# Output projection of the mixer: which row tiles use the seven-product scheme, and how the residual pages are loaded and recycled around it

A Trainium2 kernel in Tile, reviewed for correctness before it was run.

## The reference

~~~python
import jax, jax.numpy as jnp
from jax import lax
D_MODEL = 1024
BATCH = 1
SEQ = 1024
DEPTH = 1
N_ATTN_HEADS = 8
HEAD_DIM = 64
ATTN_WIDTH = N_ATTN_HEADS * HEAD_DIM
N_CONV_GROUPS = 8
CONV_GROUP_DIM = 64
CONV_WIDTH = N_CONV_GROUPS * CONV_GROUP_DIM
CONV_KSIZE = 3
D_FF = 2816
Q_BLOCK = 128
N_SUBLAYERS = 3
N_MOD = 3
EPS = 1e-6
FFN_RES_WEIGHT = 0.5
MIX_IN_WIDTH = 3 * CONV_WIDTH + 3 * ATTN_WIDTH + 2 * D_MODEL
kernel_name = "hybrid_shortconv_stickbreaking_macaron_block"
def rmsnorm(x, g):
    xf = x.astype(jnp.float32)
    inv = lax.rsqrt(jnp.mean(xf * xf, axis=-1, keepdims=True) + EPS)
    return (xf * inv).astype(x.dtype) * g
def modulate(x, shift, scale):
    return x * (1 + scale[:, None, :]) + shift[:, None, :]
def swiglu(x, w_gu, w_down):
    g, u = jnp.split(x @ w_gu, 2, axis=-1)
    return (jax.nn.silu(g) * u) @ w_down
def short_conv(b_gate, c_gate, xin, conv_w):
    v = c_gate * xin
    S = v.shape[1]
    vp = jnp.pad(v, ((0, 0), (CONV_KSIZE - 1, 0), (0, 0)))
    y = conv_w[0] * vp[:, 0:S, :]
    for k in range(1, CONV_KSIZE):
        y = y + conv_w[k] * vp[:, k:k + S, :]
    return b_gate * y
def stick_breaking_attention(q, k, v):
    S = q.shape[2]
    scale = HEAD_DIM ** -0.5
    qf = q.astype(jnp.float32)
    kf = k.astype(jnp.float32)
    vf = v.astype(jnp.float32)
    outs = []
    for i in range(S // Q_BLOCK):
        start = i * Q_BLOCK
        end = start + Q_BLOCK
        q_blk = qf[:, :, start:end, :]
        k_c = kf[:, :, :end, :]
        v_c = vf[:, :, :end, :]
        z = jnp.einsum('bhqd,bhkd->bhqk', q_blk, k_c) * scale
        t_pos = start + jnp.arange(Q_BLOCK)
        s_pos = jnp.arange(end)
        valid = s_pos[None, :] < t_pos[:, None]
        sp = jnp.where(valid, jax.nn.softplus(z), 0.0)
        rem = lax.cumsum(sp, axis=3, reverse=True) - sp
        log_a = jax.nn.log_sigmoid(z) - rem
        a = jnp.where(valid, jnp.exp(log_a), 0.0)
        outs.append(jnp.einsum('bhqk,bhkd->bhqd', a, v_c))
    return jnp.concatenate(outs, axis=2).astype(q.dtype)
def mixer(u, w_mix_in, b_merge, conv_w, w_conv_out, w_attn_out, w_out):
    B, S, _ = u.shape
    proj = u @ w_mix_in
    idx = [CONV_WIDTH, 2 * CONV_WIDTH, 3 * CONV_WIDTH,
           3 * CONV_WIDTH + ATTN_WIDTH, 3 * CONV_WIDTH + 2 * ATTN_WIDTH,
           3 * CONV_WIDTH + 3 * ATTN_WIDTH, 3 * CONV_WIDTH + 3 * ATTN_WIDTH + D_MODEL]
    cb, cc, cx, q, k, v, ga, gb = jnp.split(proj, idx, axis=-1)
    ya = short_conv(cb, cc, cx, conv_w) @ w_conv_out
    def heads(t):
        return t.reshape(B, S, N_ATTN_HEADS, HEAD_DIM).transpose(0, 2, 1, 3)
    o = stick_breaking_attention(heads(q), heads(k), heads(v))
    o = o.transpose(0, 2, 1, 3).reshape(B, S, ATTN_WIDTH)
    yb = o @ w_attn_out
    merged = jax.nn.sigmoid(ga + b_merge[0]) * ya + jax.nn.sigmoid(gb + b_merge[1]) * yb
    return merged @ w_out
def setup_inputs(seed: int = 0) -> dict:
    key = jax.random.key(seed)
    ks = jax.random.split(key, 24)
    f32 = jnp.float32
    L, D = DEPTH, D_MODEL
    def nrm(k, shape, s):
        return jax.random.normal(k, shape, f32) * s
    return {
        "x": nrm(ks[0], (BATCH, SEQ, D), 1.0),
        "c": nrm(ks[1], (BATCH, D), 1.0),
        "w_ada": nrm(ks[2], (L, D, N_SUBLAYERS * N_MOD * D), 0.5 * D ** -0.5),
        "b_ada": nrm(ks[3], (L, N_SUBLAYERS * N_MOD * D), 0.02),
        "norm1_g": 1.0 + nrm(ks[4], (L, D), 0.02),
        "ffn1_w_gu": nrm(ks[5], (L, D, 2 * D_FF), D ** -0.5),
        "ffn1_w_down": nrm(ks[6], (L, D_FF, D), D_FF ** -0.5),
        "norm2_g": 1.0 + nrm(ks[7], (L, D), 0.02),
        "w_mix_in": nrm(ks[8], (L, D, MIX_IN_WIDTH), D ** -0.5),
        "b_merge": nrm(ks[9], (L, 2, D), 0.02),
        "conv_w": nrm(ks[10], (L, CONV_KSIZE, CONV_WIDTH), CONV_KSIZE ** -0.5),
        "w_conv_out": nrm(ks[11], (L, CONV_WIDTH, D), CONV_WIDTH ** -0.5),
        "w_attn_out": nrm(ks[12], (L, ATTN_WIDTH, D), ATTN_WIDTH ** -0.5),
        "w_out": nrm(ks[13], (L, D, D), D ** -0.5),
        "norm3_g": 1.0 + nrm(ks[14], (L, D), 0.02),
        "ffn2_w_gu": nrm(ks[15], (L, D, 2 * D_FF), D ** -0.5),
        "ffn2_w_down": nrm(ks[16], (L, D_FF, D), D_FF ** -0.5),
        "final_g": 1.0 + nrm(ks[17], (D,), 0.02),
    }
def reference(x, c, w_ada, b_ada, norm1_g, ffn1_w_gu, ffn1_w_down, norm2_g,
              w_mix_in, b_merge, conv_w, w_conv_out, w_attn_out, w_out,
              norm3_g, ffn2_w_gu, ffn2_w_down, final_g):
    B = x.shape[0]
    c_act = jax.nn.silu(c)
    h = x
    for l in range(DEPTH):
        mod = (c_act @ w_ada[l] + b_ada[l]).reshape(B, N_SUBLAYERS, N_MOD, D_MODEL)
        u = modulate(rmsnorm(h, norm1_g[l]), mod[:, 0, 0], mod[:, 0, 1])
        h = h + FFN_RES_WEIGHT * mod[:, 0, 2][:, None, :] * swiglu(u, ffn1_w_gu[l], ffn1_w_down[l])
        u = modulate(rmsnorm(h, norm2_g[l]), mod[:, 1, 0], mod[:, 1, 1])
        y = mixer(u, w_mix_in[l], b_merge[l], conv_w[l], w_conv_out[l], w_attn_out[l], w_out[l])
        h = h + mod[:, 1, 2][:, None, :] * y
        u = modulate(rmsnorm(h, norm3_g[l]), mod[:, 2, 0], mod[:, 2, 1])
        h = h + FFN_RES_WEIGHT * mod[:, 2, 2][:, None, :] * swiglu(u, ffn2_w_gu[l], ffn2_w_down[l])
    return rmsnorm(h, final_g)
_drawn_inputs = setup_inputs
def setup_inputs(seed=0):
    import zlib
    import numpy as np
    out = dict(_drawn_inputs(seed))
    spreads = {}
    factors = {'norm1_g': 8.0,
     'norm2_g': 7.217,
     'b_merge': 8.0,
     'norm3_g': 64.0,
     'final_g': 8.093,
     'w_attn_out': 3.04}
    for name, (base, spread) in spreads.items():
        noise = np.random.default_rng([zlib.crc32(name.encode()), seed]).standard_normal(out[name].shape)
        drawn = base * np.exp(spread * noise) if base else spread * noise
        out[name] = __import__('jax').numpy.asarray(drawn.astype(out[name].dtype))
    for name, factor in factors.items():
        out[name] = (out[name] * factor).astype(out[name].dtype)
    return out
~~~

## The kernel before

This version passed the check below.

Parts that the change does not touch are left out, as marked.

~~~python
from contextlib import ExitStack
import concourse.bass as bass
import concourse.tile as tile
from concourse import mybir
from concourse._compat import with_exitstack
F32 = mybir.dt.float32
F32R = mybir.dt.float32r
AF = mybir.ActivationFunctionType
ALU = mybir.AluOpType
P = 128
T = 1024
D = 1024
KT = D // P
HALF = 512
NF = 22
NH = 8
EPS = 1e-6
C_BADA, C_N1, C_N2, C_N3, C_FG, C_BM, C_CW, C_END = 0, 72, 80, 88, 96, 104, 120, 132
BANKS = {"za": 3, "fb": 2, "dn": 2, "st": 1}
PAGES = {"R": 8, "U": 16, "H": 8, "X": 4, "WR": 3, "WS": 7}
BLOCKS = ("B11", "B21", "T2", "T1", "T3", "B22", "T4")
SLOT = {"B11": 0, "B21": 1, "B22": 2, "T1": 3, "T2": 4, "T3": 5, "T4": 6}
PAIRS = [(f, f + 1) for f in range(2, NF, 2)]
GROUPS_DN = ((0, 1, 2, 3), (4, 5, 6), (7, 8, 9))
GROUPS = (((0, 3), (1, 2)), ((4,), (5,), (6,), (7,)))
LAG = 2
LEAD = 0.2
CHUNK = 4
PRE = 6
FILL0 = 0.9
FILL = 0.74
GLAG = 8
LASTO = 4
LASTC = (512, 768, 1024)
PEST = 4
XK = 6
LNEXP = "natural_log_exp_and_others"
def hcols(h):
    return slice(h * HALF, (h + 1) * HALF)
@with_exitstack
def block_kernel(
    ctx: ExitStack,
    tc: tile.TileContext,
    xT: bass.AP,
    c_row: bass.AP,
    vecs: bass.AP,
    w_ada: bass.AP,
    w_gu1: bass.AP,
    w_dc1: bass.AP,
    w_ds1: bass.AP,
    w_mix: bass.AP,
    w_v: bass.AP,
    w_co: bass.AP,
    w_ao: bass.AP,
    w_o: bass.AP,
    w_gu2: bass.AP,
    w_dc2: bass.AP,
    w_ds2: bass.AP,
    outT: bass.AP,
):
    nc = tc.nc
    dma = nc.sync.dma_start
    act = nc.scalar.activation
    cp = ctx.enter_context(tc.tile_pool(name="cp", bufs=1))
    big = ctx.enter_context(tc.tile_pool(name="big", bufs=8))
    tp = ctx.enter_context(tc.tile_pool(name="tp", bufs=2))
    ps = ctx.enter_context(tc.tile_pool(name="ps", bufs=1, space=bass.MemoryType.PSUM))
    dram = ctx.enter_context(tc.tile_pool(name="dram", bufs=1, space=bass.MemoryType.DRAM))
    def page(tag, name, dt=F32):
        return big.tile([P, T], dt, tag=tag, bufs=PAGES[tag], name=name)
    def bank(tag, name):
        return ps.tile([P, HALF], F32, tag=tag, bufs=BANKS[tag], name=name)
    def tmp(tag, name, dt=F32):
        return tp.tile([P, HALF], dt, tag=tag, bufs=2, name=name)
    def split(raw, name, tag="WS", lo=nc.vector, behind=None):
        wh = page(tag, f"{name}h", F32R)
        wl = page(tag, f"{name}l", F32R)
        with tc.issue_after(behind) if behind else ExitStack():
            nc.scalar.copy(out=wh, in_=raw)
            lo.tensor_tensor(out=wl, in0=raw, in1=wh.bitcast(F32), op=ALU.subtract)
        return wh, wl
    def load_split(src, name, tag="WS"):
        raw = page("WR", f"{name}r")
        dma(out=raw, in_=src)
        return split(raw, name, tag)
    def halves(pg, w=HALF):
        return pg[:, :w], pg[:, w:2 * w]
    def put_split(hi, lo, src):
        nc.scalar.copy(out=hi, in_=src)
        nc.vector.tensor_tensor(out=lo, in0=src, in1=hi.bitcast(F32), op=ALU.subtract)
    class Whole:
        def __init__(self, hi, lo):
            self.hi, self.lo = hi, lo
        def at(self, c):
            return self.hi[:, c], self.lo[:, c]
    class Halves:
        def __init__(self, tag, name):
            self.pages = [None, None]
            self.tag, self.name = tag, name
        def new(self, h):
            tag = self.tag[h] if isinstance(self.tag, tuple) else self.tag
            self.pages[h] = page(tag, f"{self.name}{h}", F32R)
            return halves(self.pages[h])
        def at(self, c):
            h, o = divmod(c.start, HALF)
            w = c.stop - c.start
            hi, lo = halves(self.pages[h])
            return hi[:, o:o + w], lo[:, o:o + w]
    def prod(out, terms, first=True, last=True, more=False):
        n = len(terms)
        for i, (l, r) in enumerate(terms):
            mm = nc.tensor.matmul(out, l, r, start=first and not more and i == 0, stop=last and i == n - 1,
                                  skip_group_check=more)
        return mm.ins
    def steps(out, ts):
        for i in range(0, len(ts), CHUNK):
            prod(out, ts[i:i + CHUNK], i == 0, i + CHUNK >= len(ts))
            yield
    def term(whl, idx, u, cols):
        hi, lo = whl
        uh, ul = u.at(cols)
        w = slice(idx * P, (idx + 1) * P)
        return [(hi[:, w], uh), (hi[:, w], ul), (lo[:, w], uh)]
    def terms(whl, idx, us, cols):
        return [t for kt, u in enumerate(us) for t in term(whl, idx + kt, u, cols)]
    act_last = {}
    def act_table(name, after):
        with tc.issue_after(after):
            return nc.scalar.preload_act_table_set(name).ins
    nc.scalar.preload_act_table(AF.Silu)
    R = []
    acc = page("WS", "acc_a")
    cb = page("WS", "cb")
    vec = cp.tile([P, C_END], F32, name="vec")
    crow = page("WS", "crow")[0:1, :]
    dma(out=crow, in_=c_row)
    for kt in range(KT):
        r = page("R", f"x{kt}")
        dma(out=r[:, :HALF], in_=xT[kt, :, :HALF])
        R.append(r)
    dma(out=vec, in_=vecs)
    ident = cp.tile([P, P], F32, name="ident")
    nc.gpsimd.memset(ident, 1.0)
    nc.gpsimd.affine_select(out=ident, in_=ident, pattern=[[-1, P]], compare_op=ALU.is_equal,
                            fill=0.0, base=0, channel_multiplier=1)
    mask1 = cp.tile([P, P], F32, name="mask1")
    nc.gpsimd.memset(mask1, 0.0)
    nc.gpsimd.affine_select(out=mask1, in_=mask1, pattern=[[-1, P]], compare_op=ALU.is_gt,
                            fill=1.0, base=0, channel_multiplier=1)
    onesd = cp.tile([P, P], F32, name="onesd")
    nc.gpsimd.memset(onesd, 1.0 / D)
    ones1 = cp.tile([1, P], F32, name="ones1")
    nc.gpsimd.memset(ones1, 1.0)
    epsb = cp.tile([P, 1], F32, name="epsb")
    nc.gpsimd.memset(epsb, EPS)
    mods = [cp.tile([P, KT], F32, name=f"mod{m}") for m in range(9)]
    def ada_block(m, nb, tag, behind=None):
        w = page(tag, f"wa{m}_{nb}")
        act_last["ada"] = dma(out=w, in_=w_ada[m * KT + nb]).ins
        with tc.issue_after(behind) if behind else ExitStack():
            nc.vector.scalar_tensor_tensor(out=w, in0=w, scalar=1.0, in1=cb, op0=ALU.mult, op1=ALU.mult,
                                           accum_out=mods[m][:, nb:nb + 1])
    def ada_bias(m, c=slice(0, KT)):
        nc.vector.tensor_add(out=mods[m][:, c], in0=mods[m][:, c],
                             in1=vec[:, C_BADA + 8 * m + c.start:C_BADA + 8 * m + c.stop])
    def scale_gain(a, m, gcol, c=slice(0, KT)):
        nc.vector.scalar_tensor_tensor(out=a[:, c], in0=mods[m][:, c], scalar=1.0,
                                       in1=vec[:, gcol + c.start:gcol + c.stop], op0=ALU.add, op1=ALU.mult)
    gain = [cp.tile([P, KT], F32, name=f"gain{s}") for s in range(3)]
    def ada(m, tag):
        for nb in range(KT):
            ada_block(m, nb, tag)
        ada_bias(m)
        if m % 3 == 1:
            scale_gain(gain[m // 3], m, (C_N1, C_N2, C_N3)[m // 3])
        if m in (2, 8):
            nc.vector.tensor_scalar_mul(out=mods[m], in0=mods[m], scalar1=0.5)
    def ssq(acc, kt, c, nm, add=nc.vector, first=0):
        if kt == first:
            act(out=acc[:, c], in_=R[kt][:, c], func=AF.Square)
        else:
            s = tmp("sg", f"sq{nm}")
            act_last["ssq"] = act(out=s, in_=R[kt][:, c], func=AF.Square).ins
            add.tensor_tensor(out=acc[:, c], in0=acc[:, c], in1=s, op=ALU.add)
    def mean(acc, c, nm):
        v = bank("st", f"nv{nm}")[:, :c.stop - c.start]
        prod(v, [(onesd, acc[:, c])])
        return v
    def rstd(v, nm, w=HALF):
        y = tmp("ot", f"ny{nm}")[:, :w]
        a = tmp("ah", f"na{nm}")[:, :w]
        if "lnexp" not in act_last or act_last["lnexp"][0] is not act_last["silu"]:
            act_last["lnexp"] = (act_last["silu"], act_table(LNEXP, act_last["silu"]))
        with tc.issue_after(act_last["lnexp"][1]):
            act(out=a, in_=v, func=AF.Ln, bias=epsb, scale=1.0)
            act_last["rstd"] = act(out=y, in_=a, func=AF.Exp, scale=-0.5).ins
        nc.vector.scalar_tensor_tensor(out=a, in0=v, scalar=EPS, in1=y, op0=ALU.add, op1=ALU.mult)
        nc.vector.scalar_tensor_tensor(out=a, in0=a, scalar=-0.5, in1=y, op0=ALU.mult, op1=ALU.mult)
        nc.vector.scalar_tensor_tensor(out=y, in0=a, scalar=1.5, in1=y, op0=ALU.add, op1=ALU.mult)
        return y
    def modulate(dst, y, h, kt, a, b, lo_eng=None, behind=None):
        t = R[kt][:, hcols(h)]
        with tc.issue_after(behind) if behind else ExitStack():
            act_last["mod"] = nc.vector.scalar_tensor_tensor(out=t, in0=t, scalar=a[:, kt:kt + 1], in1=y,
                                                             op0=ALU.mult, op1=ALU.mult).ins
        hi, lo = dst.new(h)
        bias = b[:, kt:kt + 1]
        hi_ins = act(out=hi, in_=t, func=AF.Identity, bias=bias, scale=1.0).ins
        if lo_eng:
            act(out=t, in_=t, func=AF.Identity, bias=bias, scale=1.0)
            lo_eng.tensor_tensor(out=lo, in0=t, in1=hi.bitcast(F32), op=ALU.subtract)
        else:
            lo_ins = nc.vector.scalar_tensor_tensor(out=lo, in0=t, scalar=bias, in1=hi.bitcast(F32),
                                                    op0=ALU.add, op1=ALU.subtract).ins
            if h == 0 and kt == 1:
                act_last["hi"], act_last["lo"] = hi_ins, lo_ins
            return lo_ins
    def modulate_all(u, y, h, a, b):
        los = []
        for kt in range(KT):
            los.append(modulate(u[kt], y, h, kt, a, b, None, los[kt - 2] if kt >= 2 else None))
    def diff(eng, out, a, b):
        eng.tensor_tensor(out=out, in0=a, in1=b, op=ALU.subtract)
    def strassen(w1, w2, n, B, nm, sink):
        w = n * P
        (a11f, a12f), (a21f, a22f) = halves(w1, w), halves(w2, w)
        def part(name, src):
            hi, lo = halves(page("WS", f"{nm}{name}", F32R), w)
            put_split(hi, lo, src)
            return hi, lo
        a11 = part("a", a11f)
        s3f = tmp("al", f"{nm}s3")[:, :w]
        diff(nc.gpsimd, s3f, a11f, a21f)
        nc.gpsimd.tensor_tensor(out=a21f, in0=a21f, in1=a22f, op=ALU.add)
        diff(nc.gpsimd, a11f, a21f, a11f)
        a12 = part("d", a12f)
        s2 = part("b", a11f)
        diff(nc.gpsimd, a12f, a12f, a11f)
        s1 = part("e", a21f)
        s3 = part("c", s3f)
        s4 = part("g", a12f)
        a22 = part("f", a22f)
        def mm(b, a, block, more=False):
            hi, lo = a
            ts = []
            for k, (uh, ul) in enumerate(B[block]):
                c = slice(k * P, (k + 1) * P)
                ts += [(hi[:, c], uh), (hi[:, c], ul), (lo[:, c], uh)]
            prod(b, ts, more=more)
        def out(tag, b):
            t = tmp(tag, f"{nm}{tag}")
            nc.scalar.copy(out=t, in_=b)
            return t
        x, y, z = (bank(t, f"{nm}{t}") for t in ("za", "fb", "dn"))
        mm(x, a11, "B11")
        u1 = out("ot", x)
        mm(y, a12, "B21")
        sink("11", u1, y)
        mm(x, s2, "T2", True)
        u2 = out("ah", x)
        mm(z, s1, "T1")
        p5 = out("ot", z)
        mm(x, s3, "T3", True)
        sink("22", p5, x)
        mm(z, s4, "B22", True)
        sink("12", u2, z)
        mm(x, a22, "T4", True)
        sink("21", None, x)
    class Operand:
        def __init__(self, nm, tags, first=("U", "X")):
            self.nm, self.tags = nm, tags
            self.u = [Halves(first if kt < 4 else "U", f"{nm}u{kt}") for kt in range(KT)]
        def sums(self, b=None, hs=()):
            n = KT // 2
# ... lines 275 to 280 left out
            for j in range(n):
# ... lines 282 to 287 left out
                diff(nc.vector, f21, f21, f22)
                for k, f in (("T1", f11), ("T3", f12), ("T2", f22), ("T4", f21)):
                    self.f[k, j] = f
        def split(self, *blocks):
            for k in blocks:
                for j in range(KT // 2):
# ... lines 294 to 296 left out
    class Ffn:
        def __init__(self, w_gu, w_dc, w_ds, gate, nm, ring, tags):
            self.w_gu, self.w_dc, self.w_ds, self.gate, self.nm, self.ring = w_gu, w_dc, w_ds, gate, nm, ring
            self.tags = {"B11": "U", "T2": "U", "B21": "U", "T3": tags, "T1": tags, "T4": "X", "B22": "U"}
            self.op = Operand(nm, self.tags)
            self.u = self.op.u
            self.w = {}
            self.hc = dram.tile([4, P, T], F32, name=f"{nm}hc_d")
            self.hd = dram.tile([len(PAIRS), 7, P, HALF], F32, name=f"{nm}hd_d")
        def load(self, f, tag="WS"):
            n = self.nm
            self.w[f] = (load_split(self.w_gu[f], f"{n}g{f}", tag), load_split(self.w_gu[NF + f], f"{n}u{f}", tag))
        def glu(self, f, h, bg, bu):
            n = self.nm
# ... lines 311 to 335 left out
        def pair(self, p):
# ... lines 337 to 347 left out
            def up(i, a, b):
# ... lines 349 to 351 left out
                nc.vector.tensor_add(out=h[i], in0=a, in1=b)
                nc.gpsimd.tensor_tensor(out=h[i], in0=h[i], in1=g[i], op=ALU.mult)
            for o, sink in ((0, gate), (NF, up)):
                w = []
# ... lines 356 to 360 left out
        def down(self, src, done, keep=None, final=False):
            n = self.nm
            tags = dict(self.tags, T1="H", T3="H")
            off = 0
            for gi, ps_ in enumerate(GROUPS_DN):
                k = len(ps_)
                B = {}
# ... lines 368 to 374 left out
                for q in range(KT // 2):
# ... lines 376 to 383 left out
                    def sink(i, a, b):
# ... lines 385 to 387 left out
                        if a is None:
                            nc.vector.scalar_tensor_tensor(out=R[dt][:, c], in0=b, scalar=g, in1=R[dt][:, c],
                                                           op0=ALU.mult, op1=ALU.add)
                            return
                        t = tmp("sg" if i[0] == i[1] else "hf", f"{n}d{gi}{q}{i}")
                        nc.vector.tensor_add(out=t, in0=a, in1=b)
                        act(out=t, in_=t, func=AF.Identity, scale=g)
                        nc.vector.tensor_tensor(out=R[dt][:, c], in0=R[dt][:, c], in1=t, op=ALU.add)
                    strassen(*w, k, B, f"{n}d{gi}{q}", sink)
                off += 2 * k * P
            hs = [Halves("U", f"{n}hc{f}") for f in range(2)]
            wd = [load_split(self.w_dc[f], f"{n}dc{f}") for f in range(2)]
            for h in range(2):
                for f in range(2):
# ... lines 402 to 406 left out
            else:
                acc = page("WS", f"{n}acc")
            def tail(dt, c):
                ssq(acc, dt, c, f"{n}{dt}_{c.start}", nc.gpsimd)
            def tail_final(dt, c):
                i, first = divmod(dt, KT // 2)
                if first == 0:
                    act(out=sums[i][:, c], in_=R[dt][:, c], func=AF.Square)
                else:
                    q = page("H", f"{n}q{dt}_{c.start}")[:, :c.stop - c.start]
                    act(out=q, in_=R[dt][:, c], func=AF.Square)
                    (nc.gpsimd, nc.vector)[i].tensor_tensor(out=sums[i][:, c], in0=sums[i][:, c], in1=q,
                                                            op=ALU.add)
            spans = [hcols(0), hcols(1)]
            if final:
                spans[1:] = [slice(a, b) for a, b in zip(LASTC, LASTC[1:])]
            for h, c in enumerate(spans):
                for dt in range(KT):
                    b = bank(("dn", "fb")[dt % 2], f"{n}dn{dt}{h}")[:, :c.stop - c.start]
                    prod(b, [t for w, u in zip(wd, hs) for t in term(w, dt, u, c)])
                    nc.vector.scalar_tensor_tensor(out=R[dt][:, c], in0=b, scalar=self.gate[:, dt:dt + 1],
                                                   in1=R[dt][:, c], op0=ALU.mult, op1=ALU.add)
                    if keep is not None:
                        dma(out=keep[dt, :, c], in_=R[dt][:, c])
# ... lines 431 to 434 left out
                else:
                    v = mean(acc, c, f"{n}{h}")
                done(v, c)
    v0 = bank("st", "nva0")
# ... lines 439 to 442 left out
    for kt in range(PEST, KT):
        q = acc[:, :HALF] if kt == PEST else page("U", f"sqa{kt}0")[:, :HALF]
        act_last["ssq"] = act(out=q, in_=R[kt][:, :HALF], func=AF.Square).ins
        if kt > PEST:
            act_last["sum"] = nc.vector.tensor_tensor(out=acc[:, :HALF], in0=acc[:, :HALF], in1=q, op=ALU.add).ins
    prod(v0, [(onesd, acc[:, :HALF])], False, True)
    for h in range(2):
        b = bank("za", f"cb{h}")
        prod(b, [(ones1, crow[:, hcols(h)])])
        act_last["silu"] = act(out=cb[:, hcols(h)], in_=b, func=AF.Silu).ins
    with tc.issue_after(act_last["ssq"]):
        act_last["lnexp"] = (act_last["silu"], act_table(LNEXP, act_last["silu"]))
    with tc.high_priority(40):
# ... lines 456 to 462 left out
    for kt in range(KT):
# ... lines 464 to 468 left out
        if kt < 3:
            for k, first in (("g", 0), ("u", NF)):
                raws.append((k, page("WR", f"s{k}{kt}r")))
                dma(out=raws[-1][1], in_=w_gu1[first + kt])
        ada_bias(0, one)
        ada_bias(1, one)
        scale_gain(gain[0], 1, C_N1, one)
        modulate(u1[kt], ys[0], 0, kt, gain[0], mods[0], nc.gpsimd)
        for k, raw in raws:
            sw[k, kt] = split(raw, f"s{k}{kt}", "WS" if kt == 2 else "H", nc.vector if kt else nc.gpsimd,
                              act_last["mod"] if kt else act_last["rstd"])
        if kt == KT // 2:
            sw["g", 3] = load_split(w_gu1[3], "sg3", "U")
        if kt == XK:
            for k in range(KT):
                with tc.issue_after(act_last["ada"]):
                    dma(out=R[k][:, HALF:], in_=xT[k, :, HALF:])
                ssq(acc, k, hcols(1), f"a{k}1")
            with tc.high_priority(40):
                ys.append(rstd(mean(acc, hcols(1), "a1"), "a1"))
    sw["u", 3] = load_split(w_gu1[NF + 3], "su3", "U")
    modulate_all(u1, ys[1], 1, gain[0], mods[0])
    for kt in range(KT):
# ... lines 492 to 500 left out
    def final(v, c):
        w = c.stop - c.start
        y = rstd(v, f"fin{c.start}", w)
        for kt in range(0, KT, 2):
            fo = page("WS", f"fo{kt}_{c.start}")[:, :2 * w]
            for i in range(2):
                o = fo[:, i * w:(i + 1) * w]
                g = vec[:, C_FG + kt + i:C_FG + kt + i + 1]
                if kt == KT - 2 or kt == 2 and c.start == 0:
                    act(out=o, in_=R[kt + i][:, c], func=AF.Identity, scale=g)
                    nc.gpsimd.tensor_tensor(out=o, in0=o, in1=y, op=ALU.mult)
                else:
                    nc.vector.scalar_tensor_tensor(out=o, in0=R[kt + i][:, c], scalar=g, in1=y,
# ... lines 514 to 517 left out
            else:
                dma(out=outT[kt:kt + 2, :, c].rearrange("k p c -> p k c"),
                    in_=fo.rearrange("p (k c) -> p k c", k=2))
    m2 = Operand("b", {"T2": "U", "T3": "H", "T1": "H", "T4": "R"})
    u2 = m2.u
    def norm2(v, c):
# ... lines 524 to 526 left out
    with tc.issue_after(act_last["ada"]):
        for f, h in ((3, 1), (0, 1), (1, 1), (2, 1)):
            f1.gu(f, h)
            if (f, h) == (1, 1):
                f1.op.sums(mods[0], (1,))
                f1.op.split("T2", "T1", "T3")
        f1.op.split("T4")
        for p in range(1, len(PAIRS)):
            f1.pair(p)
# ... lines 536 to 542 left out
        res_d = dram.tile([KT, P, T], F32, name="res_d")
        f1.down(xT, norm2, res_d)
    g_d = [dram.tile([KT, P, T], F32, name=f"g{ab}_d") for ab in "ab"]
    o_d = dram.tile([4, P, T], F32, name="o_d")
    v_d = dram.tile([8, P, T], F32, name="v_d")
    qk_d = dram.tile([4, 2, 2, P, T], F32, name="qk_d")
    cv_d = dram.tile([4, P, T], F32, name="cv_d")
    wv = [load_split(w_v[0], "wv0", "WS")]
    with tc.issue_after(act_last["hi"]), tc.issue_after(act_last["lo"]):
        for i in range(1, 4):
            wv.append(load_split(w_v[i], f"wv{i}", "WS" if i < 3 else "H"))
    for q in range(2):
        js = range(4 * q, 4 * q + 4)
# ... lines 556 to 570 left out
        if q == 0:
            m2.sums(mods[3], (0, 1))
            m2.split("T2", "T1")
    m2.split("T3", "T4")
    def mix_pair(i1, i2, nm, sink):
        w = []
# ... lines 577 to 598 left out
    def conv(ft):
# ... lines 600 to 605 left out
        def sink_c(i, a, b):
# ... lines 607 to 611 left out
            sum_of(v, a, b)
            nc.gpsimd.tensor_tensor(out=v, in0=v, in1=xs[i], op=ALU.mult)
        def sink_b(i, a, b):
            f, v, h = block(i)
# ... lines 616 to 619 left out
            for d in range(3):
# ... lines 621 to 623 left out
                else:
                    s = d if h == 0 else 0
                    nc.vector.scalar_tensor_tensor(out=t[:, s:], in0=v[:, o + s - d:o + HALF - d], scalar=w,
                                                   in1=t[:, s:], op0=ALU.mult, op1=ALU.add)
            nc.gpsimd.tensor_tensor(out=y, in0=y, in1=t, op=ALU.mult)
            dma(out=cv_d[f, :, hcols(h)], in_=y)
        for first, sink in ((8, sink_x), (4, sink_c), (0, sink_b)):
            mix_pair(first + ft, first + ft + 1, f"cv{first}{ft}", sink)
    def sigmoid(**kw):
        act_last["silu"] = act(func=AF.Sigmoid, **kw).ins
# ... lines 634 to 638 left out
    V, Q, KA, KB = {}, {}, {}, {}
# ... lines 640 to 658 left out
    def gate_fill(which, n):
        nm = f"g{'ab'[which]}{n}"
        wg = load_split(w_mix[24 + 8 * which + n], f"w{nm}", "U")
        yield
        for h in range(2):
# ... lines 664 to 671 left out
    def ya_fill(n):
        if n == 0:
            for p in range(4):
                raw = page("WR", f"cr{p}")
                dma(out=raw, in_=cv_d[p])
                cv.append(Whole(*split(raw, f"c{p}", "U")))
        if n % 2 == 0:
            wco[0] = load_split(w_co[n // 2], f"wco{n}", "U")
        yield
        for h in range(2):
# ... lines 682 to 694 left out
    A = {}
    def rows(hd, idx):
        a = page("H" if idx[0] > 3 else "WS", f"a{hd}_{idx[0]}")
        r = page("WS", f"r{hd}_{idx[0]}")
        tot = 0
        for i in idx:
            W = P * (i + 1)
            A[hd, i] = (a, tot)
            for k0 in range(0, W, HALF):
# ... lines 704 to 710 left out
                if diag:
                    d = slice(tot + W - P, tot + W)
                    nc.vector.tensor_tensor(out=r[:, d], in0=r[:, d], in1=mask1, op=ALU.max)
                    nc.gpsimd.affine_select(out=a[:, d], in_=a[:, d], pattern=[[-1, P]], compare_op=ALU.is_gt,
                                            fill=0.0, base=0, channel_multiplier=1)
                    c = r[:, tot:tot + W][:, ::-1]
# ... lines 717 to 724 left out
        o = bank("st", f"o{hd}{hf}")
        def weights(j):
            i0 = max(4 * hf, j)
            c = slice((i0 - 4 * hf) * P, HALF)
            w = HALF - c.start
            tb = bank("dn", f"t{hd}{hf}{j}")
            for i in range(i0, 4 * hf + 4):
                a, off = A[hd, i]
                act_last['att'] = nc.tensor.transpose(tb[:, (i - 4 * hf) * P:(i - 4 * hf + 1) * P],
                                    a[:, off + j * P:off + (j + 1) * P], ident).ins
            ah = tmp("ah", f"ah{hd}{hf}{j}", F32R)
            al = tmp("al", f"al{hd}{hf}{j}", F32R)
            nc.scalar.copy(out=ah[:, :w], in_=tb[:, c])
            nc.vector.tensor_sub(out=al[:, :w], in0=tb[:, c], in1=ah[:, :w].bitcast(F32))
            return j, c, ah[:, :w], al[:, :w]
        def values(j, c, ah, al):
            v = V[hd][:, j * P:(j + 1) * P]
            nc.tensor.matmul(o[:, c], v, ah, start=(j == 0), stop=False)
            act_last['att'] = nc.tensor.matmul(o[:, c], v, al, start=False, stop=(j == nj - 1)).ins
        ready = []
        for j in range(nj):
            ready.append(weights(j))
            yield
            if j >= LAG:
                values(*ready.pop(0))
                yield
        while ready:
            values(*ready.pop(0))
            yield
        s = rows64[hd % 2]
        ot = tmp("ot", f"ot{hd}{hf}")
        nc.scalar.copy(out=ot[s], in_=o[64:128])
        nc.vector.tensor_add(out=ot[s], in0=ot[s], in1=o[0:64])
        dma(out=o_d[hd // 2, s, hcols(hf)], in_=ot[s])
    load_head(0)
    gates = chain(*(gate_fill(i // KT, i % KT) for i in range(2 * KT)), *(ya_fill(n) for n in range(KT)))
    for _ in range(PRE):
        step(gates)
    att = []
    last = None
    acc = 0.0
    for hd in range(NH):
        for hf in range(2):
            if hf == 1 and hd < 7:
                load_head(hd + 1)
            x = chain(*(rows(hd, idx) for idx in GROUPS[hf]))
            nx = (4, 8)[hf]
            y = av(*last) if last else iter(())
            ny = (17, 9)[hf] if last else 0
            order = sorted([((k + 0.5) / nx, 0) for k in range(nx)]
                           + [(LEAD + (1 - LEAD) * (k + 0.5) / ny, 1) for k in range(ny)])
            for _, which in order:
                step((x, y)[which])
                att.append(act_last['att'])
                acc += (FILL0, FILL)[hd > 0]
                while acc >= 1:
                    acc -= 1
                    with tc.issue_after(att[max(0, len(att) - GLAG)]):
                        step(gates)
            for _ in x: pass
            for _ in y: pass
            last = (hd, hf)
    for _ in av(7, 1):
        with tc.issue_after(att[-1]):
            step(gates)
    for _ in gates:
        pass
    oh = []
    for p in range(4):
        raw = page("WR", f"or{p}")
        dma(out=raw, in_=o_d[p])
        oh.append(Whole(*split(raw, f"o{p}", "H")))
    mo = Operand("m", {"T2": "H", "T1": "H", "T3": "X", "T4": "R"}, ("U", "U"))
    mg = mo.u
    for n in range(KT):
        R[n] = page("R", f"mr{n}")
        if n % 2 == 0:
            wao = load_split(w_ao[n // 2], f"wao{n}", "X")
        for h in range(2):
            c = hcols(h)
            hi, lo = mg[n].new(h)
            dma(out=lo.bitcast(F32), in_=g_d[1][n, :, c])
            dma(out=hi.bitcast(F32), in_=g_d[0][n, :, c])
            b = bank(("za", "fb")[h], f"byb{n}{h}")
            prod(b, terms(wao, 4 * (n % 2), oh, c))
            m = R[n][:, c]
            nc.vector.tensor_mul(out=m, in0=lo.bitcast(F32), in1=b)
            nc.vector.tensor_tensor(out=m, in0=m, in1=hi.bitcast(F32), op=ALU.add)
            put_split(hi, lo, m)
    mo.sums()
    mo.split("T2", "T1", "T3", "T4")
    def residual(kts):
        for kt in kts:
            R[kt] = page("R", f"res{kt}")
            dma(out=R[kt], in_=res_d[kt])
    residual(range(KT - LASTO))
    acc3 = page("WS", "acc3")
    res2_d = dram.tile([KT, P, T], F32, name="res2_d")
    def out_sum(n, h, b):
        c = hcols(h)
        nc.vector.scalar_tensor_tensor(out=R[n][:, c], in0=b, scalar=mods[5][:, n:n + 1], in1=R[n][:, c],
                                       op0=ALU.mult, op1=ALU.add)
        dma(out=res2_d[n, :, c], in_=R[n][:, c])
        ssq(acc3, n, c, f"c{n}{h}", nc.gpsimd, h)
    def out_half(n, h, wo):
        b = bank("fb", f"bo{n}{h}")
        prod(b, terms(wo, 0, mg, hcols(h)))
        out_sum(n, h, b)
    def out_pair(n):
        w = []
        for i in (n, n + 1):
            w.append(page("WR", f"wo{i}"))
            dma(out=w[-1], in_=w_o[i])
        def sink(i, a, b):
            if a is not None:
                t = tmp("sg" if i[0] == i[1] else "hf", f"bo{n}{i}")
                nc.vector.tensor_add(out=t, in0=a, in1=b)
                b = t
            out_sum(n + int(i[0]) - 1, int(i[1]) - 1, b)
        strassen(*w, KT // 2, mo.B, f"bo{n}", sink)
    f2 = Ffn(w_gu2, w_dc2, w_ds2, mods[8], "s", "R", "H")
    def norm3(v, c):
        h = c.start // HALF
        y = rstd(v, f"c{h}")
        modulate_all(f2.u, y, h, gain[2], mods[6])
    for n in range(0, KT - LASTO, 2):
        out_pair(n)
    residual(range(KT - LASTO, KT))
    wos = [load_split(w_o[n], f"wo{n}", "WS" if n >= KT - 3 else "X") for n in range(KT - LASTO, KT)]
    f2.load(1, "H")
    f2.load(0, "H")
    for h in range(2):
        for i in range(LASTO):
            out_half(KT - LASTO + i, h, wos[i])
        norm3(mean(acc3, hcols(h), f"c{h}"), hcols(h))
    b0 = {(w, f): bank("za" if w == "g" else "fb", f"t{w}{f}") for f in (1, 0) for w in "gu"}
    for kt in range(KT):
        for (w, f), b in b0.items():
            prod(b, term(f2.w[f][w == "u"], kt, f2.u[kt], hcols(0)), kt == 0, kt == KT - 1)
    for f in (1, 0):
        f2.glu(f, 0, b0["g", f], b0["u", f])
    for f in (1, 0):
        f2.gu(f, 1)
    f2.op.sums(mods[6], (0, 1))
    f2.op.split("T2", "T1", "T3")
    f2.op.split("T4")
    for p in range(len(PAIRS)):
        f2.pair(p)
    f2.down(res2_d, final, final=True)
def layout(inputs):
    import numpy as np
    g = {k: np.asarray(v) for k, v in inputs.items()}
    def cols(v):
        return np.ascontiguousarray(v.reshape(-1, P).T)
    def tiles(w):
        k, n = w.shape
        return np.ascontiguousarray(w.reshape(k // P, P, n // P, P).transpose(2, 1, 0, 3)).reshape(n // P, P, k)
    def half_tiles(w):
        return np.ascontiguousarray(
            w.reshape(4, P, 4, 2, P).transpose(2, 1, 3, 0, 4)).reshape(4, P, 1024)
    def down(w):
        t = w.reshape(NF, P, KT, P)
        order = [PAIRS[p][i] for ps in GROUPS_DN for i in range(2) for p in ps]
        s = t[order].transpose(2, 1, 0, 3).reshape(KT, P, len(order) * P)
        return np.ascontiguousarray(w.reshape(NF, P, D)[:2]), np.ascontiguousarray(s)
    dc1, ds1 = down(g["ffn1_w_down"][0])
    dc2, ds2 = down(g["ffn2_w_down"][0])
    vecs = np.concatenate([cols(g["b_ada"][0]), cols(g["norm1_g"][0]), cols(g["norm2_g"][0]),
                           cols(g["norm3_g"][0]), cols(g["final_g"]), cols(g["b_merge"][0]),
                           cols(g["conv_w"][0])], axis=1)
    wm = g["w_mix_in"][0]
    return [
        ("xT", np.ascontiguousarray(g["x"][0].T).reshape(KT, P, T)),
        ("c_row", g["c"]),
        ("vecs", np.ascontiguousarray(vecs)),
        ("w_ada", np.ascontiguousarray(g["w_ada"][0].T).reshape(9 * KT, P, D)),
        ("w_gu1", tiles(g["ffn1_w_gu"][0])),
        ("w_dc1", dc1),
        ("w_ds1", ds1),
        ("w_mix", tiles(wm)),
        ("w_v", np.ascontiguousarray(
            wm[:, 2560:3072].reshape(4, 2, P, 512).transpose(0, 2, 1, 3)).reshape(4, P, 1024)),
        ("w_co", half_tiles(g["w_conv_out"][0])),
        ("w_ao", half_tiles(g["w_attn_out"][0])),
        ("w_o", tiles(g["w_out"][0])),
        ("w_gu2", tiles(g["ffn2_w_gu"][0])),
        ("w_dc2", dc2),
        ("w_ds2", ds2),
    ]
def kernel(**inputs):
    import numpy as _np
    import concourse.bacc as _bacc
    import concourse.tile as _tile
    from concourse import mybir as _mybir
    from concourse.bass_utils import run_bass_kernel_spmd as _run
    nc = _bacc.Bacc("TRN2", target_bir_lowering=False, num_devices=1)
    arrays, args = {}, []
    for name, a in layout(inputs):
        arrays[f"in_{name}_dram"] = a
        args.append(nc.dram_tensor(f"in_{name}_dram", a.shape, _mybir.dt.from_np(a.dtype), kind="ExternalInput").ap())
    args.append(nc.dram_tensor("out_0_dram", (KT, P, T), F32, kind="ExternalOutput").ap())
    with _tile.TileContext(nc, schedule_with_timeline_sim=True) as tc:
        block_kernel(tc, *args)
    r = _run(nc, [arrays], core_ids=[0])
    got = _np.asarray(r.results[0]["out_0_dram"]).reshape(D, T)
    return _np.ascontiguousarray(got.T).reshape(1, T, D)
~~~

## The change

The output projection now computes row tiles 0 and 1 directly at the start, tiles 2 to 5 as two seven-product pairs, and only tiles 6 and 7 directly at the end, so that less direct work stands between the pairs and the third norm. Direct work on tiles 0 and 1 can start while the operands `T2` and `T4` are still being split. The eight `R` pages are recycled in finer steps: tiles 0 and 1 are stored to `res2_d`, lend their slots to tiles 4 and 5, and are reloaded as `rb0` and `rb1` before the norm. The sum of squares now always starts at row 0, so the `first` argument of `ssq` goes away.

~~~diff
--- before.py
+++ after.py
@@ -29,9 +29,9 @@
 PRE = 6
 FILL0 = 0.9
 FILL = 0.74
 GLAG = 8
-LASTO = 4
+LASTO = 2
 LASTC = (512, 768, 1024)
 PEST = 4
 XK = 6
 LNEXP = "natural_log_exp_and_others"
@@ -174,10 +174,10 @@
         if m % 3 == 1:
             scale_gain(gain[m // 3], m, (C_N1, C_N2, C_N3)[m // 3])
         if m in (2, 8):
             nc.vector.tensor_scalar_mul(out=mods[m], in0=mods[m], scalar1=0.5)
-    def ssq(acc, kt, c, nm, add=nc.vector, first=0):
-        if kt == first:
+    def ssq(acc, kt, c, nm, add=nc.vector):
+        if kt == 0:
             act(out=acc[:, c], in_=R[kt][:, c], func=AF.Square)
         else:
             s = tmp("sg", f"sq{nm}")
             act_last["ssq"] = act(out=s, in_=R[kt][:, c], func=AF.Square).ins
@@ -811,22 +811,23 @@
             nc.vector.tensor_mul(out=m, in0=lo.bitcast(F32), in1=b)
             nc.vector.tensor_tensor(out=m, in0=m, in1=hi.bitcast(F32), op=ALU.add)
             put_split(hi, lo, m)
     mo.sums()
-    mo.split("T2", "T1", "T3", "T4")
-    def residual(kts):
+    def residual(*kts):
         for kt in kts:
             R[kt] = page("R", f"res{kt}")
             dma(out=R[kt], in_=res_d[kt])
-    residual(range(KT - LASTO))
+    mo.split("T1", "T3")
+    residual(0, 1)
+    mo.split("T2", "T4")
     acc3 = page("WS", "acc3")
     res2_d = dram.tile([KT, P, T], F32, name="res2_d")
     def out_sum(n, h, b):
         c = hcols(h)
         nc.vector.scalar_tensor_tensor(out=R[n][:, c], in0=b, scalar=mods[5][:, n:n + 1], in1=R[n][:, c],
                                        op0=ALU.mult, op1=ALU.add)
         dma(out=res2_d[n, :, c], in_=R[n][:, c])
-        ssq(acc3, n, c, f"c{n}{h}", nc.gpsimd, h)
+        ssq(acc3, n, c, f"c{n}{h}", nc.gpsimd)
     def out_half(n, h, wo):
         b = bank("fb", f"bo{n}{h}")
         prod(b, terms(wo, 0, mg, hcols(h)))
         out_sum(n, h, b)
@@ -846,12 +847,21 @@
     def norm3(v, c):
         h = c.start // HALF
         y = rstd(v, f"c{h}")
         modulate_all(f2.u, y, h, gain[2], mods[6])
-    for n in range(0, KT - LASTO, 2):
-        out_pair(n)
-    residual(range(KT - LASTO, KT))
-    wos = [load_split(w_o[n], f"wo{n}", "WS" if n >= KT - 3 else "X") for n in range(KT - LASTO, KT)]
+    for n in range(LASTO):
+        wo = load_split(w_o[n], f"wo{n}")
+        for h in range(2):
+            out_half(n, h, wo)
+    residual(2, 3)
+    out_pair(2)
+    residual(4, 5)
+    out_pair(4)
+    wos = [load_split(w_o[n], f"wo{n}") for n in range(KT - LASTO, KT)]
+    residual(6, 7)
+    for n in range(LASTO):
+        R[n] = page("R", f"rb{n}")
+        dma(out=R[n], in_=res2_d[n])
     f2.load(1, "H")
     f2.load(0, "H")
     for h in range(2):
         for i in range(LASTO):
~~~

## The check

The check is the build for the chip, then a run in the instruction-level simulator with its race detector on. The run must end, and the outputs must be finite and agree with the reference within bounds. The ways it can end:

A. it passes
B. a data race: two accesses to the same memory (SBUF, PSUM or DRAM) that nothing orders, a PSUM bank conflict among them
C. a semaphore race: a wait that different increments can meet, or an increment or clear that is not ordered with a wait and can change what the wait sees
D. deadlock or hang: instructions wait on each other for ever, whether the build finds the cycle, the simulator stops, or the run times out
E. NaN or inf turns up in an output or on the way
F. wrong values: finite, but they differ from the reference by more than the check allows
G. a read of memory that was never written or still holds another tile's data, or an access out of bounds
H. the build refuses the kernel: no space, an operand or instruction that the hardware rules do not allow, or a check of the builder such as low-precision accumulation
I. the chip stops the program with an error

## The review, before the run

The place that deserves the least trust is the `R` tag, which has 8 slots and is full at every step, so it is counted first.

**R slots.** `mr0..mr7` fill all 8. `sums` leaves T1 and T3 in `f11` and `f12`, and T4 and T2 in `f21` and `f22`. The visible line `diff(nc.vector, f21, f21, f22)` and the block names place the first two in rows 0..3 and the others in rows 4..7. The old order needed the same thing, since the first T4 page could only take a slot of rows 0..3.
- `mo.split("T1", "T3")` frees mr0..mr3. `residual(0, 1)` takes two of them.
- T4_0 and T4_1 take the other two. T4_0 is the last reader of mr4, so T4_2 can take it. T4_3 takes mr5.
- `residual(2, 3)` takes mr6 and mr7 after T4_2 and T4_3 are split. Now res0..res3 and four T4 pages make 8.
- `residual(4, 5)` needs res0 and res1 to be released. Their last users are the stores and squares of `out_half(0..1)`, which depend on nothing later.
- `out_pair(4)` is the last reader of T4. Its four slots go to res6, res7, rb0 and rb1. The total is 8 again.

Each first write waits only on work that stands earlier in the code, so there is no slot cycle.

**Rebinding R[0] and R[1] before T2 and T4 are split.** The results are recorded by `self.f[k, j] = f`. The split bodies are not shown, but their operands were stored for this purpose, and T2 and T4 live in rows 4..7.

**The reload.** `dma(out=R[n], in_=res2_d[n])` reads a whole row that two half-row stores in `out_sum` wrote. The Trainium skill, "DMA: Bandwidth & Descriptors", says DMAs are ordered only by waiting for the completion semaphore. `res2_d` is a pool tile, so Tile emits that wait, as it does for `res_d` and `o_d`. Rows 0 and 1 get no later `out_sum`, so the reload is final. The later `f2.down(res2_d, ...)` still finds all eight rows.

**acc3.** `kt == 0` now starts both halves, and `out_half(0, 0)` and `out_half(0, 1)` are traced before any other row. The old `first=h` was needed because the "22" sink reached half 1 first with row 1. That order is gone, since the pairs start at row 2. The other visible callers, `tail` and the `a{k}1` call, start at row 0 and never passed `first`.

**WS slots (7).** First writes run wo0h, wo0l, acc3, wo1h, wo1l, which makes 5. Parts a and d of `out_pair(2)` make 7, and b waits for wo0. Later acc3 and six parts fill the tag, and part f waits for a, which is read by `mm(x, a11, "B11")`. The old second pair ran under the same pressure. `wos` now needs 4 pages beside acc3, against 6 before.

**H, X, U, WR.** H holds T1 (4) and T2 (4). `f2.load` takes 8 after `out_pair(4)`. X holds T3 only and is free for `f2.u` half 1. U holds the 16 `mg` pages. The half-0 pages are released after `out_half(6..7, 0)`, and `norm3` then needs 8. WR has 3 slots, and each pair holds 2 raw tiles until its parts are made, as before.

**PSUM.** `out_half` uses `fb` (2 banks), one whole bank per accumulation. The pairs use `za`, `fb` and `dn` unchanged, including the `more` accumulations.

**Coverage.** Rows 0 and 1 are direct, `out_pair(2)` and `out_pair(4)` cover 2..5, and `KT - LASTO + i` gives 6 and 7. Each row's residual is loaded before its sink is traced.

**In-place modulation.** `norm3` on half 0 overwrites `R[kt][:, hcols(0)]`. The stores and squares of that half are tracked readers, and half 1 of rows 6 and 7 is disjoint.

**Numerics.** The same three-term split products are used. Only the choice of rows per scheme and the summation order of the squares change.

What is left is an unseen use of `LASTO` or `first` in the omitted lines, or an allocator quirk at the full `R` tag.

A 0.91, B 0.015, C 0.005, D 0.03, E 0.005, F 0.015, G 0.01, H 0.008, I 0.002

Forecast: A

## The result

The version passed the check.

## An earlier try

An earlier version of this change deadlocked:

~~~text
DeadlockException: Deadlock detected!
Tile res4_11414 (needed by I-11415, InstDMACopy from kernel.py::818) is waiting for a slot of tag 'R' of pool 'big' (bufs=8); all of that tag's slots are held by mT40_11117, mT41_11120, mT42_11123, mT43_11126, res0_11101, res1_11103, res2_11261, res3_11263.
Tile sp00d_12123 (needed by I-12124, InstTensorCopy from kernel.py::89) is waiting for a slot of tag 'WS' of pool 'big' (bufs=7); all of that tag's slots are held by acc3_11129, bo4f_11445, sp00a_12116, wo6h_11573, wo6l_11574, wo7h_11579, wo7l_11580.
Tile sw22_3_12248 (needed by I-12249, InstDMACopy from kernel.py::358) is waiting for a slot of tag 'WR' of pool 'big' (bufs=3); all of that tag's slots are held by sw0_2_12112, sw0_3_12114, sw22_2_12246.
Tile bo61_11709 (needed by I-11710, InstMatmult from kernel.py::112) is waiting for a slot of tag 'fb' of pool 'ps' (bufs=2); all of that tag's slots are held by bo60_11607, bo70_11637.
If the tiles on a line above must be live at the same time, raise bufs= for their tag or give some of them another tag.
  line 932, in kernel: with _tile.TileContext(nc, schedule_with_timeline_sim=True) as tc:
~~~

From that version to this one:

~~~diff
--- before.py
+++ after.py
@@ -847,22 +847,26 @@
     def norm3(v, c):
         h = c.start // HALF
         y = rstd(v, f"c{h}")
         modulate_all(f2.u, y, h, gain[2], mods[6])
     for n in range(LASTO):
         wo = load_split(w_o[n], f"wo{n}")
         for h in range(2):
             out_half(n, h, wo)
     residual(2, 3)
-    for n in range(LASTO, KT - LASTO, 2):
-        out_pair(n)
-        residual(n + 2, n + 3)
+    out_pair(2)
+    residual(4, 5)
+    out_pair(4)
     wos = [load_split(w_o[n], f"wo{n}") for n in range(KT - LASTO, KT)]
+    residual(6, 7)
+    for n in range(LASTO):
+        R[n] = page("R", f"rb{n}")
+        dma(out=R[n], in_=res2_d[n])
     f2.load(1, "H")
     f2.load(0, "H")
     for h in range(2):
         for i in range(LASTO):
             out_half(KT - LASTO + i, h, wos[i])
         norm3(mean(acc3, hcols(h), f"c{h}"), hcols(h))
     b0 = {(w, f): bank("za" if w == "g" else "fb", f"t{w}{f}") for f in (1, 0) for w in "gu"}
     for kt in range(KT):
         for (w, f), b in b0.items():
~~~

## Which parts matter

Each of these was run through the same check:

- the change without its part at lines 33 to 33 (from `LASTO = 4`) of the kernel before: deadlocked ("DeadlockException: Deadlock detected! / Tile wo7h_11719 (needed by I-11721, InstTensorCopy from kernel.py::79) is waiting for a slot of tag 'WS' of pool 'big' (bufs=7); all of that tag's slots are held by acc3_11129, wo4h_11701, wo4l_11702, wo5h_11707, wo5l_11708, wo6h_11713, wo6l_11714. / Tile sw22_2_12518 (needed by I-12519, InstDMACopy from kernel.py::358) is waiting for a slot of tag 'WR' of pool 'big' (bufs=3); all of that tag's slots are held by sw0_2_12384, sw0_3_12386, wo7r_11717.")
- the change without its part at lines 178 to 179 (from `def ssq(acc, kt, c, nm, add=nc.vector, first=0):`) of the kernel before: passed the check

## Why

The riskiest place is the `R` tag with its 8 slots. The earlier try shows what it needs.

**The earlier try.** There the loop ran `out_pair(n)` and then `residual(n + 2, n + 3)`, and rows 0 and 1 were never reloaded. The tool says `res4_11414` waits for tag `R`, held by the four T4 pages and `res0` to `res3`.

In code order, the load of `res4` stands after `out_pair(2)` and before `out_pair(4)`. All eight holders were first written before it, and each had a reader still to come after it. The T4 pages are read last in `out_pair(4)` by `mm(x, a22, "T4", True)`. `res0` to `res3` are read by `norm3`, which waits for the squares of every row, row 4 included, and whose `modulate` works in place on `R[kt]`.

So the waiter waits for T4 to be released, and that release waits in turn for `R[4]`. Read from the code, the link is this. The T4 product accumulates onto bank `x` after `sink("22", p5, x)` has read it. That sink's `sg` temporary is first written behind the `sg` tile of `ssq` for row 4, half 0, which squares `R[4]`. The dump agrees that the T4 product had not run, because `bo4f_11445`, its weight part, still held a `WS` slot.

**Why the present version holds.** The line `R[n] = page("R", f"rb{n}")` gives later readers a new tile. The last users of `res0` and `res1` are then the updates, stores and squares of `out_half(0..1, h)`, all earlier than `residual(4, 5)`. Two slots come free without T4. After `out_pair(4)` the four T4 slots serve `res6`, `res7`, `rb0` and `rb1`. The count is 4 + 4 before the second pair and 8 rows after it.

**The reload.** `dma(out=R[n], in_=res2_d[n])` reads what the two half-row stores of `out_sum` wrote. `res2_d` is a pool tile, so Tile orders the load after both stores. Nothing updates rows 0 and 1 between the stores and the reload. Reading `res_d` instead would lose the mixer's contribution to those rows (not run).

**WS.** `wos` is now split with the default tag `WS`: two rows take 4 pages beside `acc3`. With `LASTO = 4` put back, the same line wants 8 pages, and the run deadlocked. `wo7h` waits, while `acc3` and the pages of `wo4`, `wo5` and `wo6` hold the 7 slots.

In code order the three rows are split before `wo7`. Their last readers, `out_half(4..6, 1)`, come after it, and after `out_half(7, 0)` because the `h` loop is outermost. Their `fb` banks are first written after that of `out_half(7, 0)`, which needs `wo7`.

**The sum of squares.** The change without its edit to `ssq` itself passed. With no caller passing `first`, `kt == first` is `kt == 0`. What matters is that `out_sum` no longer passes `h`. Row 0 is now traced first in both halves, so `first=1` in half 1 would have made row 0 add into an `acc3` half that nobody had written (not run).

**Not settled.** The step from the earlier try to this version both reloads rows 0 and 1 and moves `residual(6, 7)` after `wos`. No run separates the two. The holder list and the code point to the reload; nothing shown makes the move necessary.

## On a chip

No chip run is shown. The reload through `res2_d` needs each store's full completion count before the load is issued; the Trainium skill, "DMA: Bandwidth & Descriptors", says that sharing a queue does not order the two, so a chip run rests on the waits Tile emits. Whether the finer recycling of `R` saves time is supported by nothing shown.

## The review in hindsight

The forecast was right, and one step decided it: "`residual(4, 5)` needs res0 and res1 to be released. Their last users are the stores and squares of `out_half(0..1)`, which depend on nothing later." The earlier try failed exactly there, with `res0` and `res1` among the holders of tag `R`. The tile numbers in that dump also fit the order the review traced for the start: `res0` and `res1`, then the T4 pages.

The `WS` count was also sound. The review noted that `wos` "now needs 4 pages beside acc3"; the run with `LASTO = 4` shows what happens when that line wants 8.

One statement is loose: X "is free for `f2.u` half 1". By `Operand`'s default `first=("U", "X")` for `kt < 4`, only four of those eight pages use X and the rest use U. Nothing turned on it. The comparison "The old second pair ran under the same pressure" is an analogy rather than a count, though the parts were counted just before it.

## What to carry to other kernels

When pages of a full tag are loaded in finer steps, list for each new load the tiles that hold the slots and the last reader of each in code order. If every holder has a reader after the load, and no holder can be released until that load has run, the build will deadlock. Storing a tile and rebinding its name to a later reload ends the first tile's life early and can break such a cycle. A constant that also sets how many weight pages are live at once must be counted again against its tag whenever it or the tag changes.
